# A change to a kernel

A Trainium2 kernel in Tile. Each change is traced through the code before it is run; then its result is given, and at the end why.

## The inputs

From the reference program:

~~~python
D_MODEL = 1024
BATCH = 1
SEQ = 512
DEPTH = 1
HEAD_DIM = 64
BLK = 128
RMS_EPS = 1e-6
NSA_HEADS = 8
NSA_KV_GROUPS = 2
NSA_CMP_LEN = 32
NSA_CMP_STRIDE = 16
NSA_CMP_HIDDEN = 256
NSA_SLC_LEN = 64
NSA_N_SEL = 16
NSA_WINDOW = 512
DIL_CONFIGS = ((128, 1), (512, 4), (2048, 16))
DIL_HEADS_PER_GROUP = 4
DIL_HEADS = DIL_HEADS_PER_GROUP * len(DIL_CONFIGS)
D_FF = ((8 * D_MODEL // 3 + 127) // 128) * 128
Q_NSA = NSA_HEADS * HEAD_DIM
KV_NSA = NSA_KV_GROUPS * HEAD_DIM
GATE_NSA = NSA_HEADS * 3
QKV_DIL = DIL_HEADS * HEAD_DIM
IN_DIM = Q_NSA + 6 * KV_NSA + GATE_NSA + 3 * QKV_DIL + 2 * D_MODEL
DIL_OUT = DIL_HEADS_PER_GROUP * HEAD_DIM
kernel_name = "hybrid_nsa_dilated_macaron_block"
_drawn_inputs = setup_inputs
def setup_inputs(seed: int = 0) -> dict:
    key = jax.random.key(seed)
    ks = iter(jax.random.split(key, 32))
    def w(shape, fan_in):
        return jax.random.normal(next(ks), (DEPTH,) + shape, jnp.float32) * fan_in ** -0.5
    def gain():
        return 1.0 + 0.01 * jax.random.normal(next(ks), (DEPTH, D_MODEL), jnp.float32)
    inp = {}
    inp["x"] = jax.random.normal(next(ks), (BATCH, SEQ, D_MODEL), jnp.float32)
    inp["ffn1_pre"] = gain()
    inp["ffn1_post"] = gain()
    inp["ffn1_w_gate"] = w((D_MODEL, D_FF), D_MODEL)
    inp["ffn1_w_up"] = w((D_MODEL, D_FF), D_MODEL)
    inp["ffn1_w_down"] = w((D_FF, D_MODEL), D_FF)
    inp["mix_pre"] = gain()
    inp["mix_post"] = gain()
    inp["w_in"] = w((D_MODEL, IN_DIM), D_MODEL)
    inp["nsa_pe_k"] = 0.1 * jax.random.normal(next(ks), (DEPTH, NSA_CMP_LEN, HEAD_DIM), jnp.float32)
    inp["nsa_w_ck1"] = w((NSA_CMP_LEN * HEAD_DIM, NSA_CMP_HIDDEN), NSA_CMP_LEN * HEAD_DIM)
    inp["nsa_w_ck2"] = w((NSA_CMP_HIDDEN, HEAD_DIM), NSA_CMP_HIDDEN)
    inp["nsa_pe_v"] = 0.1 * jax.random.normal(next(ks), (DEPTH, NSA_CMP_LEN, HEAD_DIM), jnp.float32)
    inp["nsa_w_cv1"] = w((NSA_CMP_LEN * HEAD_DIM, NSA_CMP_HIDDEN), NSA_CMP_LEN * HEAD_DIM)
    inp["nsa_w_cv2"] = w((NSA_CMP_HIDDEN, HEAD_DIM), NSA_CMP_HIDDEN)
    inp["w_nsa_o"] = w((Q_NSA, D_MODEL), Q_NSA)
    inp["w_dil_o"] = w((DIL_OUT, D_MODEL), DIL_OUT)
    inp["w_mix_out"] = w((D_MODEL, D_MODEL), D_MODEL)
    inp["ffn2_pre"] = gain()
    inp["ffn2_post"] = gain()
    inp["ffn2_w_gate"] = w((D_MODEL, D_FF), D_MODEL)
    inp["ffn2_w_up"] = w((D_MODEL, D_FF), D_MODEL)
    inp["ffn2_w_down"] = w((D_FF, D_MODEL), D_FF)
    return inp
def setup_inputs(seed=0):
    import zlib
    import numpy as np
    out = dict(_drawn_inputs(seed))
    spreads = {}
    factors = {'ffn1_pre': 6.258,
     'ffn1_post': 8.0,
     'mix_pre': 5.249,
     'mix_post': 47.695,
     'nsa_pe_k': 8.0,
     'ffn2_pre': 64.0,
     'ffn2_post': 64.0,
     'nsa_pe_v': 8.0}
    for name, (base, spread) in spreads.items():
        noise = np.random.default_rng([zlib.crc32(name.encode()), seed]).standard_normal(out[name].shape)
        drawn = base * np.exp(spread * noise) if base else spread * noise
        out[name] = __import__('jax').numpy.asarray(drawn.astype(out[name].dtype))
    for name, factor in factors.items():
        out[name] = (out[name] * factor).astype(out[name].dtype)
    return out
~~~

## The kernel

This version passes the check below. Parts that the changes do not touch are left out, as marked.

~~~python
from contextlib import ExitStack
import concourse.bass as bass
import concourse.tile as tile
from concourse import mybir
from concourse.masks import make_identity
F32 = mybir.dt.float32
F32R = mybir.dt.float32r
BF16 = mybir.dt.bfloat16
I32 = mybir.dt.int32
AF = mybir.ActivationFunctionType
OP = mybir.AluOpType
AX = mybir.AxisListType
PSUM = bass.MemoryType.PSUM
P = 128
D = 1024
S = 512
KT = D // P
NT = S // P
DFF = 2816
NF = DFF // P
MIX_TAIL = 8
BUSY = 19
RESET = 4
PLAIN = 2
AHEAD = 2
STAGED = 5
SHIFT = 48
KEEP = 4
X_TAGS = ("of", "of") + ("CB",) * 9
SUMS = [(p,) for p in range(11)] + [(11, 12)]
GATES_AHEAD = 4
LAG = 2
EPS = 1e-6
NCMP = 31
FILL = 1e36
FLOOR = 1e32
C_Q, C_KC, C_VC, C_KS, C_VS, C_KW, C_VW, C_G = 0, 512, 640, 768, 896, 1024, 1152, 1280
C_QD, C_KD, C_VD, C_GA = 1304, 2072, 2840, 3608
SLOTS = dict(x=8, Q=4, KA=4, KB=4, V=4, W=2, SP=11, PT=8, of=2, ring=3, CB=1, dm=1)
E_TAGS = ["Q"] * 4 + ["KA"] * 4 + ["KB"] * 4 + ["x"] * 8 + ["of"] * 2
LATER = 3
LATER_TAGS = ["KB"] * 4 + ["x"] * 4, ["KA"] * 2 + ["of"] * 2 + ["x"] * 4 + ["KB"] * 4 + ["x"] * 3 + ["SP"]
T_TAGS = ["SP"] * 11 + ["dm"]
SPLIT_TAGS = dict(X=["Q"] * 4 + ["KA"] * 2, O=["V"] * 4 + ["KA"] * 2 + ["KB"] * 4 + ["PT"] * 8 + ["W"] * 2 + ["CB", "ring"],
                  Y=["Q"] * 4 + ["KA"] * 2 + ["SP"] * 6)
HOLD_TAGS = ["SP"] * 8 + ["Q"] * 4
PS_BUFS = dict(S=3, T=2, V=1, F=2)
PS_TAGS = [t for t in PS_BUFS for _ in range(PS_BUFS[t])]
AFTER_FFN, AFTER_MIX = ("SS", "FF", "SS", "TT"), ("SS", "TT", "FF", "SV")
class Layer:
    def __init__(self, ctx, tc, a):
        self.tc, self.nc, self.a = tc, tc.nc, a
        self.pool = ctx.enter_context(tc.tile_pool(name="sb", bufs=1))
        self.psum = ctx.enter_context(tc.tile_pool(name="ps", bufs=1, space=PSUM))
        self.nps = 0
        self.half = []
        self.layout()
        self.consts()
    def layout(self):
        for tag, shape, bufs in (("mhalf", [P, 1], 1), ("mark", [P, 1], 1), ("gcol", [P, KT], 1), ("ssum", [P, NT], 1)):
            self.sbt(tag, shape, bufs=bufs)
        for tag in ("x", "V", "PT", "W", "ring", "CB", "Q", "KA", "KB", "of"):
            self.slot(tag)
        self.wide()
        self.raw_tile([2, D])
        self.sbt("tmp", [P, D], bufs=2)
        self.wpair([2 * S])
        self.x_pair(0)
        self.slot("SP")
        self.slot("dm")
    def x_pair(self, shift):
        t = self.sbt("xhl", [P, 2 * KT * S + SHIFT], F32R)
        t = t[:, shift:shift + 2 * KT * S].rearrange("p (m k c) -> p m k c", m=2, k=KT)
        return t[:, 0], t[:, 1]
    def wide(self, dt=F32):
        return self.pool.tile([P, 2 * S], dt, name="CP_s", tag="CP", bufs=2)
    def slot(self, tag, dt=F32, shape=(P, S)):
        if tag == "CP":
            if not self.half:
                t = self.wide(dt)
                self.half = [t[:, S:]]
                return t[:, :S]
            return self.half.pop()
        return self.pool.tile(list(shape), dt, name=tag + "_s", tag=tag, bufs=SLOTS[tag])
    def sbt(self, tag, shape, dt=F32, bufs=1):
        return self.pool.tile(list(shape), dt, name=tag + "_t", tag=tag, bufs=bufs)
    def bank(self, tag=None):
        if tag is None:
            tag = PS_TAGS[self.nps % 8]
            self.nps += 1
        return self.psum.tile([P, S], F32, name="pb_" + tag, tag="p" + tag, bufs=PS_BUFS[tag])
    def consts(self):
        nc, a = self.nc, self.a
        self.ident = self.sbt("ident", [P, P])
        make_identity(nc, self.ident)
        self.mhalf = self.sbt("mhalf", [P, 1])
        nc.vector.memset(self.mhalf, -0.5)
    def raw(self, src, shape):
        r = self.pool.tile([P] + list(shape), F32, name="raw", tag="raw", bufs=3)
        self.nc.sync.dma_start(r, src)
        return r
    def wpair(self, shape):
        n = 1
        for s in shape:
            n *= s
        out = []
        for tag in ("whi", "wlo"):
            w = self.pool.tile([P, 1024], F32R, name=tag, tag=tag, bufs=3)[:, :n]
            if len(shape) == 2:
                w = w.rearrange("p (a b) -> p a b", b=shape[1])
            out.append(w)
        return out
    def split(self, dsthi, dstlo, src):
        self.last_cast = self.nc.scalar.copy(dsthi, src).ins
        self.last_sub = self.nc.vector.tensor_sub(dstlo, src, dsthi.bitcast(F32)).ins
    def wslots(self, src, tag):
        out = [], []
        for h in range(2):
            w = [self.slot(tag, F32R).rearrange("p (k f) -> p k f", k=4) for _ in range(2)]
            self.split(w[0], w[1], src[:, 4 * h:4 * h + 4])
            for o, v in zip(out, w):
                o.extend(v[:, k] for k in range(4))
        return out
    def ktiles(self, w):
        return [[v[:, k] for k in range(KT)] for v in w]
    def wsplit(self, src, shape):
        hi, lo = self.wpair(shape)
        self.split(hi, lo, src)
        return hi, lo
    def mm3(self, out, lhi, llo, rhi, rlo, start, stop, skip=False):
        mm = self.nc.tensor.matmul
        mm(out, lhi, rhi, start=start, stop=False, skip_group_check=skip)
        mm(out, lhi, rlo, start=False, stop=False, skip_group_check=skip)
        self.last_mm = mm(out, llo, rhi, start=False, stop=stop, skip_group_check=skip).ins
    def meansq(self, src, n, f=1.0, scale=None):
        junk = self.sbt("junk", [P, S], BF16)
        s = self.sbt("ss", [P, 1], bufs=8)
        self.nc.scalar.activation(junk[:, :n], src, AF.Square, scale=f * D ** -0.5 if scale is None else scale, accum_out=s)
        return s
    def rstd(self, parts, f=1.0):
        nc = self.nc
        eps = f * f * EPS
        v = self.sbt("rs", [P, 1], bufs=4)
        if len(parts) == 2:
            nc.vector.tensor_scalar(v, parts[0], parts[1], eps, op0=OP.add, op1=OP.add)
        else:
            nc.vector.tensor_scalar(v, parts[0], eps, None, op0=OP.add)
        r = self.sbt("rs2", [P, 1], bufs=4)
        nc.gpsimd.tensor_tensor(out=r, in0=v, in1=self.mhalf, op=OP.pow)
        return r
    def gains(self, vecs):
        out = []
        for v in vecs:
            gs = [self.slot("CP") for _ in range(2)] if v is not None else None
            for h in range(2 if gs else 0):
                self.nc.sync.dma_start(gs[h], v[h * S:(h + 1) * S].partition_broadcast(P))
            out.append(gs)
        return out
    def row_spread(self, v, tags):
        nc = self.nc
        ones = self.sbt("ones", [1, P])
        nc.vector.memset(ones, 1.0)
        out = []
        for h in range(2):
            row = self.slot("SP")[0:1]
            nc.scalar.dma_start(row, v[h * S:(h + 1) * S].unsqueeze(0))
            b = self.bank(tags[h])
            nc.tensor.matmul(b, ones, row, start=True, stop=True)
            out.append(b)
        return out
    def new_xT(self, shift):
        self.xht, self.xlt = self.x_pair(shift)
        self.xh = [self.xht[:, k] for k in range(KT)]
        self.xl = [self.xlt[:, k] for k in range(KT)]
    def squares(self, t):
        return [self.meansq(x, S) for x in self.x[2 * t:2 * t + 2]]
    def norm_steps(self, t, pre, tags):
        nc = self.nc
        xn = self.sbt("tmp", [P, D], bufs=2)
        c = slice(t * P, (t + 1) * P)
        xh, xl = self.xht, self.xlt
        pt = {}
        def scale(h, r):
            hc = slice(h * S, (h + 1) * S)
            nc.vector.scalar_tensor_tensor(xn[:, hc], self.x[2 * t + h], r, pre[h], op0=OP.mult, op1=OP.mult)
        def transpose(h):
            pt[h] = self.bank(tags[h])
            for j in range(4):
                nc.tensor.transpose(pt[h][:, j * P:(j + 1) * P], xn[:, (4 * h + j) * P:(4 * h + j + 1) * P], self.ident)
        def cast(h):
            self.last_cast = nc.scalar.copy(xh[:, 4 * h:4 * h + 4, c], pt[h].rearrange("p (j c) -> p j c", j=4)).ins
        def rest(h):
            ks = slice(4 * h, 4 * h + 4)
            nc.vector.tensor_sub(xl[:, ks, c], pt[h].rearrange("p (j c) -> p j c", j=4), xh[:, ks, c].bitcast(F32))
        return scale, transpose, cast, rest
    def norm_T(self, t, pre, tags, sq=None):
        r = self.rstd(sq or self.squares(t))
        scale, transpose, cast, rest = self.norm_steps(t, pre, tags)
        for h in range(2):
            scale(h, r)
        def transposes():
            for h in range(2):
                transpose(h)
                cast(h)
                rest(h)
        return transposes
    def down(self, acts, wload, nk, tail, tags, post, finish):
        nc = self.nc
        gain = None
        self.pending = []
        ms0, y0 = [], []
        for d in range(2):
            banks = [self.bank(tag) for tag in ("STFV", "STFS")[d]]
            held = []
            def mm(t, k, w):
                c = slice(t * P, (t + 1) * P)
                hi, lo = acts[k]
                self.mm3(banks[t], hi[:, c], lo[:, c], w[0], w[1], k == 0, k == nk - 1)
            for k0 in range(0, nk, 2):
                src = wload(d, k0)
                if d == 1 and k0 >= nk - tail:
                    for j in range(2):
                        w = [self.slot(tags.pop(0), F32R) for _ in range(2)]
# ... lines 224 to 230 left out
            if d == 0:
                gain = post()
                for t in range(NT):
                    ms0.append(self.meansq(banks[t], S))
                    nc.vector.tensor_mul(banks[t], banks[t], gain[0][0])
                    y0.append(banks[t])
                continue
            for t in range(NT):
                for k, w in held:
                    mm(t, k, w)
                if t in (1, 2) and self.pending:
                    self.pending.pop(0)()
                r = self.rstd([ms0[t], self.meansq(banks[t], S)])
                y1 = self.slot("ring")
                nc.vector.tensor_mul(y1, banks[t], gain[0][1])
                for x, y in ((self.x[2 * t], y0[t]), (self.x[2 * t + 1], y1)):
                    nc.vector.scalar_tensor_tensor(x, y, r, x, op0=OP.mult, op1=OP.add)
                finish(t, gain[1])
    def ring_of(self, gu, wd, td, tiles, loaded):
        NP = NF // 2
        self.order = [((h, p, f), gu[h, p, f]) for p in range(NP) for f in range(2) for h in range(2)][loaded:]
        for name, w in (("B11", wd[0, 0]), ("T2", td[0]), ("T3", td[3]), ("T1", td[2]), ("B21", wd[1, 0]), ("B22", wd[1, 1]),
                        ("T4", td[1])):
            self.order += [((name, k), w[:, k:min(k + 2, NP)]) for k in range(0, NP, 2)]
        self.blocks_of = {}
        self.spare = []
        for t in tiles:
            for f in range(2):
                self.refill(t[:, f])
    def spares(self):
        for _ in range(2):
            self.spare.append(self.wide())
            self.refill(self.spare[-1])
    def refill(self, v):
        if self.order and not (len(self.order[0][0]) == 2 and any(v is u for u in self.spare)):
            key, src = self.order.pop(0)
            dst = v
            if len(key) == 2:
                dst = v[:, :src.shape[1] * S].rearrange("p (k d) -> p k d", d=S)
            self.last_refill = self.nc.sync.dma_start(dst, src).ins
            self.blocks_of[key] = v
    def raw_tile(self, shape):
        return self.pool.tile([P] + list(shape), F32, name="raw", tag="raw", bufs=3)
    def ffn(self, gu, wd, td, post, finish, xsrc, aside=None, opened=None):
        nc = self.nc
        NP = NF // 2
        later = LATER if opened else NP
        chains = {}
        def blk(p, h, f):
            return self.blocks_of[h, p, f]
        def view(w):
            return [w[:, n * S:(n + 1) * S].rearrange("p (k f) -> p k f", k=4) for n in range(2)]
        def entry(src, slots=False):
            if slots:
                hi, lo = [], []
                for n in range(2):
                    w = [self.slot("SP", F32R) for _ in range(2)]
                    self.split(w[0], w[1], src[:, n * S:(n + 1) * S])
                    for o, v in zip((hi, lo), w):
                        o.append(v.rearrange("p (k f) -> p k f", k=4))
                return hi, lo
            return [view(w) for w in self.wsplit(src, [D])]
        def mms(w, h, n, b, lo=0, hi=S):
            c = slice(lo, hi)
            for j in range(4):
                k = 4 * h + j
                self.mm3(b[:, c], w[0][n][:, j], w[1][n][:, j], self.xh[k][:, c], self.xl[k][:, c], k == 0, k == KT - 1)
        def weight_sums(p):
            put = nc.gpsimd.dma_start
            add = lambda dst, src: put(dst, src, accum_op=OP.add)
            part = lambda q, e, h: wd[e, h, :, q]
            new, one, two = p < NP, 0 <= p - 1 < NP, 0 <= p - 2
            if new:
                chains[p] = r = [self.slot("PT") for _ in range(2)]
                for e in range(2):
                    put(r[e], part(p, e, 1))
            if one:
                add(chains[p - 1][0], part(p - 1, 1, 1))
            if two:
                add(chains[p - 2][0], part(p - 2, 1, 0))
            if new:
                add(r[1], part(p, 0, 1))
                add(r[0], part(p, 0, 0))
            if one:
                put(td[0, :, p - 1], chains[p - 1][0])
            if two:
                put(td[1, :, p - 2], chains[p - 2][0])
            if new:
                for e in range(2):
                    put(td[2 + e, :, p], r[e])
        e_tags, t_tags = list(E_TAGS), list(T_TAGS)
        row = opened["row"] if opened else None
        E = []
        kept = {}
        def swiglu(dst, g, u, c):
            if row is not None:
                nc.vector.tensor_mul(g, g, row[:, c])
            nc.scalar.activation(dst, g, AF.Silu)
            nc.vector.tensor_mul(dst, dst, u)
        def sums(p, ev, od):
            h = slice(0, 256), slice(256, 512)
            x, y = self.slot(X_TAGS[p] if opened else "CB" if p < KEEP else "PT"), self.slot("ring")
            nc.vector.tensor_sub(x[:, h[0]], ev[:, h[1]], od[:, h[1]])
            nc.vector.tensor_sub(x[:, h[1]], ev[:, h[0]], ev[:, h[1]])
            nc.vector.tensor_sub(ev[:, h[1]], x[:, h[0]], ev[:, h[0]])
            nc.vector.tensor_add(y[:, 0:256], od[:, h[0]], ev[:, h[1]])
            with self.tc.issue_after(self.last_refill):
                nc.sync.dma_start(self.odram[p], od)
                if opened or p < KEEP:
                    nc.sync.dma_start(self.sxdram[p], x)
                else:
                    kept[p] = x
                nc.sync.dma_start(self.ydram[p // 2][:, h[p % 2]], y[:, 0:256])
            E.append(ev)
            if opened:
                sums_behind(ev[:, 0:1], p + 1)
        def split_even(p):
            if p < later:
                hi, lo = [self.slot(e_tags.pop(0), F32R) for _ in range(2)]
                self.split(hi, lo, E[p])
                E[p] = hi, lo
        def sums_behind(src, n):
            mark = self.sbt("mark", [P, 1])
            behind = nc.gpsimd.tensor_copy(mark, src).ins
            with self.tc.issue_after(behind):
                for q in SUMS[n]:
                    weight_sums(q)
        banks = dict(opened["banks"]) if opened else {}
        if opened:
            tops = opened["tops"]
            sums_behind(row[:, 0:1], 0)
        else:
            ents = []
            self.ring_of(gu, wd, td, [self.raw_tile([2, D]) for _ in range(3)], 0)
            for f in range(2):
                for h in range(2):
                    w = entry(blk(0, h, f), len(ents) == 3)
                    self.refill(blk(0, h, f))
                    ents.append(w)
                    for n in range(2):
                        if h == 0:
                            banks[f, n] = self.bank("TTFS"[2 * f + n])
                        mms(w, h, n, banks[f, n], 0, 2 * P)
                    if len(ents) in (2, 3) and self.pending:
                        self.pending.pop(0)()
            self.spares()
            self.nps = 7
            for f in range(2):
                for h in range(2):
                    for n in range(2):
                        mms(ents[2 * f + h], h, n, banks[f, n], 2 * P, S)
        def entered(p, h, f):
            w = entry(blk(p, h, f))
            self.last_w = w[0][1]
            self.refill(blk(p, h, f))
            return w
        for p in range(PLAIN):
            acts = []
            for f in range(2):
                key = 2 * p + f
                if p:
                    ws = [None if (key, 0) in banks and h == 0 else entered(p, h, f) for h in range(2)]
                    bs = [banks[key, n] if (key, n) in banks else self.bank() for n in range(2)]
                    for h in range(2):
                        for n in range(2):
                            if ws[h]:
                                mms(ws[h], h, n, bs[n])
                else:
                    bs = [banks[f, n] for n in range(2)]
                act = self.slot("W" if f else "ring")
                swiglu(act, bs[0], bs[1], slice(0, S))
                acts.append(act)
            sums(p, *acts)
            if p == 0 and not opened:
                tops = self.token_sums(t_tags)
            split_even(p)
        t4 = tops["T4"]
        for m in range(len(t4)):
            n = 4 // len(t4)
            c = slice(m * n, m * n + n), slice(256, 512)
            self.split(self.xht[:, c[0], c[1]], self.xlt[:, c[0], c[1]], t4[m])
        tops.update(T4=self.xop(0, 256), B11=self.xop(0, 0), B21=self.xop(4, 0), B22=self.xop(4, 256))
        def product(w, top, b, start):
            for n in range(2):
                for j in range(4):
                    self.mm3(b[:, n * 256:(n + 1) * 256], w[0][n][:, j], w[1][n][:, j], tops[top][0](j), tops[top][1](j),
                             start and n == 0 and j == 0, False, True)
        state = {}
        def prep(p, name):
            st = state.setdefault(p, {})
            if name == "P1":
                src = blk(p, 0, 0)
            elif name == "P2":
# ... lines 424 to 433 left out
                src = blk(p, 0, 1)
            elif name == "P4":
                src = blk(p, 1, 1)
            else:
                src = blk(p, 1, 0)
                nc.vector.tensor_sub(src, src, st["s"][1])
            st[name] = entry(src)
            if name == "P6":
                nc.vector.tensor_sub(blk(p, 0, 1), blk(p, 0, 0), blk(p, 0, 1))
                self.refill(blk(p, 0, 0))
            elif name in ("P7", "P4", "P3"):
                self.refill(src)
        def run(p, name):
            st = state[p]
            w = st.pop(name)
            bank, top = dict(P1="XB11", P2="YB21", P6="XT2", P5="ZT1", P7="XT3", P4="XT4", P3="ZB22")[name][0:1], \
                dict(P1="B11", P2="B21", P6="T2", P5="T1", P7="T3", P4="T4", P3="B22")[name]
            start = name in ("P1", "P2", "P5")
            if start:
                st[bank] = self.bank()
            with self.tc.issue_after(self.last_mm):
                if p == PLAIN and name == "P1":
                    for _ in range(RESET):
                        nc.tensor.matmul(st[bank][:, 0:256], self.last_w[:, 0], self.last_w[:, 2:4].rearrange("p k f -> p (k f)"), start=True, stop=True)
                product(w, top, st[bank], start)
        def finished(i, p, name):
            st = state[p]
            t0, t1 = slice(0, 256), slice(256, 512)
            if name in ("P1", "P6", "P7"):
                v = self.slot("V")
                nc.scalar.copy(v, st["X"])
                st[name + "c"] = v
            if name in ("P2", "P7") and "od" not in st:
                st["ev"] = self.slot(LATER_TAGS[0][p - later] if p >= later else "ring")
                st["od"] = self.slot("W")
            if name == "P2":
                v = st["P1c"]
                nc.vector.tensor_add(v, st["Y"], v)
                swiglu(st["ev"][:, t0], v[:, t0], v[:, t1], t0)
            elif name == "P7":
                nc.vector.tensor_add(v, st["Z"], v)
                swiglu(st["od"][:, t1], v[:, t0], v[:, t1], t1)
            elif name == "P4":
                b = st["X"]
                swiglu(st["od"][:, t0], b[:, t0], b[:, t1], t0)
            elif name == "P3":
                v = st["P6c"]
                nc.vector.tensor_add(v, st["Z"], v)
                swiglu(st["ev"][:, t1], v[:, t0], v[:, t1], t1)
                ev, od = st["ev"], st["od"]
                late.extend(((i + (5 if p == NP - 2 else 1), lambda: sums(p, ev, od)), (i + (5 if p == NP - 2 else 3), lambda: split_even(p))))
                del state[p]
        todo = [(PLAIN, "P1")]
        for p in range(PLAIN, NP):
            if p + 1 < NP:
                todo += [(p, n) for n in ("P2", "P6", "P5", "P7")] + [(p + 1, "P1"), (p, "P4"), (p, "P3")]
            else:
                todo += [(p, n) for n in ("P6", "P5", "P7", "P2", "P4", "P3")]
        done, first = 0, {}
        late = []
        def do_late(i):
            while late and late[0][0] <= i:
                with self.tc.issue_after(self.last_sub):
                    late.pop(0)[1]()
        for i, (p, name) in enumerate(todo):
            while done < len(todo) and done <= i + AHEAD:
                with self.tc.issue_after(self.last_sub) if done else ExitStack():
                    prep(*todo[done])
                done += 1
            do_late(i)
            run(p, name)
            if p == NP - 1 and name in ("P4", "P3"):
                k0 = 2 * len(first)
                r = self.blocks_of.pop(("B11", k0))
                with self.tc.issue_after(self.last_sub):
                    first[k0] = self.wsplit(r.rearrange("p (k d) -> p k d", d=S), [2, S])
                self.refill(r)
            finished(i, p, name)
        do_late(len(todo) + 3)
        self.ffn_down(first, E, later, kept, wd, td, post, finish, xsrc, aside, opened)
    def xop(self, k, c):
        return [lambda j, v=v: v[k + j][:, c:c + 256] for v in (self.xh, self.xl)]
    def keep_sum(self, tags, parts):
        out = [], []
        for t in parts:
            w = [self.slot(tags.pop(0), F32R).rearrange("p (j c) -> p j c", j=2) for _ in range(2)]
            self.split(w[0], w[1], t)
            for o, v in zip(out, w):
                o.append(v)
        return [lambda j, v=v: v[j // 2][:, j % 2] for v in out]
# ... lines 524 to 527 left out
        def diff(dst, a, b):
            part = lambda v, k: v[:, k[0]:k[0] + 4, k[1]].bitcast(F32)
            if isinstance(b, tuple):
                t = self.sbt("tmp", [P, 4, 256], bufs=2)
                nc.vector.tensor_sub(t, part(self.xlt, a), part(self.xlt, b))
                nc.vector.tensor_sub(dst, part(self.xht, a), part(self.xht, b))
            else:
                t = part(self.xlt, a)
                nc.vector.tensor_sub(dst, part(self.xht, a), b)
            nc.vector.tensor_add(dst, dst, t)
        def keep(name, t):
            out[name] = self.keep_sum(tags, [t[:, 0:2], t[:, 2:4]])
# ... lines 540 to 556 left out
        def diff(k, c, b):
            t = new()
            for j in range(4):
                nc.vector.scalar_tensor_tensor(t[j // 2][:, j % 2], xt[k + j][:, c], g[:, k + j:k + j + 1], b(j),
                                               op0=OP.mult, op1=OP.subtract)
            return t
        def less(a, b):
            t = new()
            for j in range(4):
                nc.vector.tensor_sub(t[j // 2][:, j % 2], a(j), b(j))
            return t
# ... lines 568 to 580 left out
    def ffn_down(self, first, E, later, kept, wd, td, post, finish, xsrc, aside, opened):
        nc = self.nc
        NP = NF // 2
        tags = {n: list(v) for n, v in SPLIT_TAGS.items()}
        xh, xl = self.x_pair(0)
# ... lines 586 to 588 left out
        def stage(n):
            for _ in range(n):
                if srcs:
                    nm, i = srcs.pop(0)
                    t = self.slot("SP")
                    d = {"X": self.sxdram, "O": self.odram, "Y": self.ydram}[nm][i]
                    c = slice(0, 256) if nm == "Y" and 2 * i + 1 == NP else slice(0, S)
                    nc.sync.dma_start(t[:, c], d[:, c])
                    staged[nm, i] = t, c
        def split_next(nm):
# ... lines 599 to 611 left out
            parts[nm].append((hi, lo))
        def product(a, wname, banks, start, stop, side=None, tail=0, keep=None, between=None, ahead=None):
            held = []
            def mm(t, k, w):
                hi, lo = a(k, t)
                self.mm3(banks[t], hi, lo, w[0], w[1], start and k == 0, stop and k == NP - 1, True)
            for k0 in range(0, NP, 2):
                m = min(2, NP - k0)
                r = self.blocks_of.pop((wname, k0), None)
                src = r is not None and r[:, :m * S].rearrange("p (k d) -> p k d", d=S)
                if keep and k0 + m > NP - tail:
                    for j in range(m):
                        w = [self.slot(keep.pop(0), F32R) for _ in range(2)]
                        self.split(w[0], w[1], src[:, j])
                        held.append((k0 + j, w))
                    self.refill(r)
                    if side:
                        side(k0 + m - 1)
                    continue
                if r is None:
                    hi, lo = first.pop(k0)
                else:
                    hi, lo = self.wsplit(src, [m, S])
                    self.refill(r)
                if ahead:
                    with self.tc.issue_after(self.last_sub):
                        ahead(k0)
                for j in range(m):
                    k = k0 + j
                    if k >= NP - tail:
                        held.append((k, (hi[:, j], lo[:, j])))
                    else:
                        for t in range(2):
                            mm(t, k, (hi[:, j], lo[:, j]))
                    if side:
                        side(k)
            for t in range(2):
                for n, (k, w) in enumerate(held):
                    mm(t, k, w)
                    if t and n == 2 and between:
                        between(1)
                if t == 0 and between:
                    between(0)
        def half(lst, off):
            return lambda k, t: [v[:, off + t * P:off + (t + 1) * P] for v in lst[k]]
        def quarter(k, t):
            o = (k % 2) * 256 + t * P
            return [v[:, o:o + P] for v in parts["Y"][k // 2]]
        e_tags = list(LATER_TAGS[1])
        def halves_of(k0):
            for k in range(max(later, k0 + 2), min(k0 + 4, NP)):
                hi, lo = [self.slot(e_tags.pop(0), F32R) for _ in range(2)]
                self.split(hi, lo, E[k])
                E[k] = hi, lo
# ... lines 666 to 693 left out
        def square(t, y):
            return self.meansq(y, S, 2.0, scale=opened["cols"][:, t:t + 1] if opened else None)
        def factor(t, parts):
            r = self.rstd(parts, 2.0)
            if opened:
                nc.vector.tensor_mul(r, r, opened["rs"][:, t:t + 1])
            return r
        def scaled(t, h, y):
            ms[t, h] = square(t, y)
            nc.vector.tensor_mul(y, y, gain[0][h])
        def update(t, ys, r=None):
            if r is None:
                r = factor(t, [ms[t, 0], ms[t, 1]])
            for h in range(2):
                x = self.x[2 * t + h]
                nc.vector.scalar_tensor_tensor(x, ys[h], r, x, op0=OP.mult, op1=OP.add)
# ... lines 710 to 714 left out
        def settle(k):
            if k == 3:
                scaled(1, 1, d[1])
                for t in range(2):
                    update(t, (a[t], d[t]))
            elif k == 5:
                for t in range(2):
                    finish(t, gain[1])
        def between(t):
            if t == 0:
                scaled(2, 0, c[0])
            if self.pending:
                self.pending.pop(0)()
# ... lines 728 to 734 left out
    def wcols(self, segs):
        w = self.a["w_in"][0]
        n = sum(s[1] for s in segs)
        r = self.pool.tile([P, KT, n], F32, name="raw", tag="raw", bufs=3)
        o = 0
        for c, m in segs:
            self.nc.sync.dma_start(r[:, :, o:o + m], w[:, c:c + m].rearrange("(k p) f -> p k f", p=P))
            o += m
        return r
    def proj_T(self, src, bank=None, part=None, w=None):
        if w is None:
            w = [[v[:, k] for k in range(KT)] for v in self.wsplit(src, [KT, P])]
        if bank is None:
            bank = self.bank("F")
        c = slice(*(part or (0, S)))
        for k in range(KT):
            self.mm3(bank[:, c], w[0][k], w[1][k], self.xh[k][:, c], self.xl[k][:, c], k == 0, k == KT - 1)
        return bank, w
# ... lines 753 to 765 left out
    def q_parts(self, b, perm):
        nc = self.nc
        q0, q1 = self.slot("Q", F32R), self.slot("Q", F32R)
        nc.scalar.mul(q0[0:64], perm(b[0:64]), 0.125)
        nc.scalar.mul(q1[64:128], perm(b[64:128]), 0.125)
        nc.vector.scalar_tensor_tensor(q0[64:128], perm(b[0:64]), 0.125, q0[0:64].bitcast(F32), op0=OP.mult, op1=OP.subtract)
        nc.vector.scalar_tensor_tensor(q1[0:64], perm(b[64:128]), 0.125, q1[64:128].bitcast(F32), op0=OP.mult, op1=OP.subtract)
        return q0, q1
    def scores(self, out, q, ka, kb, half, qc, kc):
        mm = self.nc.tensor.matmul
        mm(out, q[:, qc], ka[:, kc], start=True, stop=False)
        mm(out, q[:, qc], kb[half][:, kc], start=False, stop=True)
    def softmax_rows(self, p, s, w, st_m, st_d):
        nc = self.nc
        nc.vector.tensor_tensor_reduce(p, s, w, -1.0, FLOOR, OP.add, OP.min, st_m)
        nc.scalar.activation(p, p, AF.Exp, bias=st_m, scale=-1.0, accum_out=st_d)
# ... lines 782 to 795 left out
    def positions(self):
        nc = self.nc
        pe = self.slot("SP")
        nc.sync.dma_start(pe[0:16, 0:P], self.a["nsa_pe_k"][0].rearrange("(j r) d -> j (r d)", r=2))
        nc.sync.dma_start(pe[16:32, 0:P], self.a["nsa_pe_v"][0].rearrange("(j r) d -> j (r d)", r=2))
        b = self.bank("T")
        nc.tensor.transpose(b[:, 0:32], pe[0:32, 0:P], self.ident[0:32, 0:32])
        self.pe = self.sbt("pe", [P, 2, 16])
        nc.vector.tensor_copy(self.pe, b[:, 0:32].rearrange("p (a j) -> p a j", a=2))
    def block_rows(self, b):
        nc = self.nc
        kc = [self.slot("SP") for _ in range(2)]
        for g in range(2):
            rows = b[64 * g:64 * g + 64]
            nc.scalar.copy(kc[g][0:64], rows)
            nc.vector.tensor_copy(kc[g][64:128, 0:S - 1], rows[:, 1:S])
        return kc
# ... lines 813 to 828 left out
    def w_cmp(self, which):
        return self.a["nsa_w_ck1" if which == 0 else "nsa_w_cv1"][0].rearrange("(j p) n -> p j n", p=P)
    def hidden_early(self, which):
        r = self.raw(self.w_cmp(which)[:, 0:8], [8, 256])
        out = []
        for i in range(0, 8, 2):
            hi, lo = [self.slot("x", F32R).rearrange("p (j n) -> p j n", j=2) for _ in range(2)]
            self.split(hi, lo, r[:, i:i + 2])
            out.extend((hi[:, j], lo[:, j]) for j in range(2))
        return out
# ... lines 839 to 853 left out
    def gelu(self):
        nc = self.nc
        m = 2 * NCMP
        x, u1 = self.slot("SP")[0:m], self.slot("SP")[0:m]
        nc.scalar.copy(x, self.hid[64:64 + m])
        nc.vector.tensor_add(x, self.hid[0:m], x)
        nc.scalar.activation(u1, x, AF.Square)
        nc.vector.tensor_scalar(u1, u1, 0.044715, 1.0, op0=OP.mult, op1=OP.add)
        nc.vector.tensor_mul(u1, u1, x)
        nc.scalar.activation(u1, u1, AF.Tanh, scale=0.7978845608028654)
        nc.vector.scalar_tensor_tensor(u1, u1, 1.0, x, op0=OP.add, op1=OP.mult)
        return u1
# ... lines 866 to 902 left out
    def v_weights(self, n=280):
        nc = self.nc
        ws = []
        w = self.a["w_in"][0].rearrange("(k p) f -> p k f", p=P)
        for k0, nk in ((0, 3), (3, 3), (6, 2)):
            r = self.pool.tile([P, nk, n], F32, name="raw", tag="raw", bufs=3)
            o = 0
            for c, m in ((C_VS, P), (C_VW, P), (C_G, 24)):
                nc.sync.dma_start(r[:, :, o:o + m], w[:, k0:k0 + nk, c:c + m])
                o += m
            ws.append(self.wsplit(r, [nk, n]))
        return ws
    def v_nsa(self, ws, n=280):
        nc = self.nc
        self.vn = []
# ... lines 918 to 932 left out
    def gated(self, d, n, g):
        nc = self.nc
        nc.vector.tensor_scalar(d, d, 1e-30, None, op0=OP.max)
        nc.vector.reciprocal(d, d)
        nc.vector.tensor_mul(d, d, g)
# ... lines 938 to 968 left out
    PLACE = {3: (0, 0), 2: (1, 0), 0: (1, 384), 1: (2, 0)}
    TPLACE = {0: (0, 0), 1: (1, 0), 3: (1, 384), 2: (2, 0)}
    def hb_scores(self, q, ka, kb, half, w):
        st = self.sbt("st", [P, 2, NT], bufs=4)
# ... lines 973 to 1012 left out
    def hb_values(self, probs, br, half, out, first):
        for kk in range(NT):
            v = self.vn[kk][:, 2 * br + half].rearrange("p h d -> p (h d)")
            for pi, pp in enumerate(probs[kk]):
                self.nc.tensor.matmul(out[:, kk * P:S], v, pp, start=first and kk == 0 and pi == 0, stop=False,
                                      skip_group_check=True)
    def fold(self, dst, half, top, bot):
        nc = self.nc
        rows = slice(64 * half, 64 * half + 64)
        far, near = (bot, top) if half == 0 else (top, bot)
        nc.scalar.copy(dst[rows], far)
        nc.vector.tensor_add(dst[rows], near, dst[rows])
# ... lines 1025 to 1050 left out
        qs, cmps, ws, live = {}, {}, {}, {}
# ... lines 1052 to 1111 left out
    def merge_unit(self, u):
        if u % 2 == 0:
            self.mraw = self.wcols([(C_GA + u * P, 2 * P)])
        b, _ = self.proj_T(self.mraw[:, :, (u % 2) * P:(u % 2 + 1) * P])
        s = self.slot("ring")
        self.nc.scalar.copy(s, b)
        self.nc.sync.dma_start(self.gdram[u], s)
# ... lines 1119 to 1225 left out
        def keep(b, g, t):
            v = self.slot(vtags[4 * g + t], F32R).rearrange("p (n h d) -> p n h d", n=4, h=2)
            src = b.rearrange("p (n d) -> p n d", n=4)
            nc.scalar.copy(v[:, :, 0], src)
            nc.vector.tensor_sub(v[:, :, 1], src, v[:, :, 0].bitcast(F32))
            return v
        r = self.wcols([(C_VD, 256)])
        ws = [self.wsplit(r[:, 4 * u:4 * u + 4], [4, 256]) for u in range(2)]
# ... lines 1234 to 1242 left out
        banks = [self.bank(tag) for tag in "SSTT"]
# ... lines 1244 to 1255 left out
        def value(g, t, hh):
            return vt[g][t][:, hh].rearrange("p h d -> p (h d)")
# ... lines 1258 to 1328 left out
    def mixer(self, post, finish, sums):
# ... lines 1330 to 1335 left out
        def fill(n):
            def f():
                for _ in range(n):
                    u = next(units, None)
                    if u is not None:
                        self.merge_unit(u)
            return f
        count = [0]
        def fill_half():
            count[0] += 1
            if count[0] % 3 == 2:
                fill(1)()
# ... lines 1348 to 1355 left out
        def load_gates(d):
            if d < KT:
                gates.append([self.slot("KB" if d < 2 else "SP") for _ in range(2)])
                for g, u in zip(gates[d], (d, 8 + d)):
                    nc.sync.dma_start(g, self.gdram[u])
        for d in range(GATES_AHEAD):
            load_gates(d)
        for d in range(KT):
            if d % 2 == 0:
                r = self.pool.tile([P, 4, 256], F32, name="raw", tag="raw", bufs=3)
# ... lines 1366 to 1390 left out
        def wload(d, k0):
            if k0 % 4 == 0:
                raw["r"] = self.raw(wm[k0 * P:(k0 + 4) * P, d * S:(d + 1) * S].rearrange("(a p) d -> p a d", p=P), [4, S])
            return raw["r"][:, k0 % 4:k0 % 4 + 2]
        self.load_x(self.xdram)
        self.down(ys, wload, KT, MIX_TAIL, ["SP"] * 11 + ["CB"] + ["KB"] * 4, post, finish)
    def load_x(self, src):
        self.x = []
        for t in range(NT):
            for h in range(2):
                x = self.slot("x")
                self.nc.sync.dma_start(x, src[t * P:(t + 1) * P, h * S:(h + 1) * S])
                self.x.append(x)
    def opening(self, gu, wd, td):
        nc, a = self.nc, self.a
        ET = mybir.EngineType
# ... lines 1407 to 1409 left out
        self.new_xT(SHIFT)
        xh, xl = self.xh, self.xl
        def lw(eng, k, n):
            eng.dma_start(raw[k // 4][:, k % 4:k % 4 + n], a["w0"][k * P:(k + n) * P].rearrange("(n p) f -> p n f", p=P))
        lw(nc.scalar, 0, 1)
        for k in range(KT):
            nc.sync.dma_start(xt[k], a["xt"][k * P:(k + 1) * P])
            if k == 0:
# ... lines 1418 to 1421 left out
        def rows(t):
            xn.append(self.sbt("tmp", [P, D], bufs=2))
            nc.sync.dma_start(xn[t], a["x"][0][t * P:(t + 1) * P])
# ... lines 1425 to 1430 left out
        nc.gpsimd.memset(ones, 1.0)
        banks = [self.bank(t) for t in "TTFSFS"]
        rowb = self.bank("V")
        ss = self.sbt("ssum", [P, NT])
        rs = self.sbt("srt", [P, NT])
        cols = self.sbt("scol", [P, NT])
        with self.tc.manual_schedule(engines={ET.Activation, ET.DVE, ET.PE}):
            nc.scalar.mul(rs[:, 0:1], self.mhalf, self.mhalf)
            for i in range(BUSY):
                nc.tensor.transpose(rowb[:, (i % 4) * P:(i % 4 + 1) * P], self.ident, self.ident)
            w = None
            for k in range(KT):
                if k % 2 == 0:
                    w = [v.rearrange("p (j f) -> p j f", j=2) for v in self.wpair([2 * S])]
# ... lines 1445 to 1447 left out
                if k == 0:
                    nc.vector.tensor_copy(hi, src)
                nc.scalar.mul(xh[k], xt[k], g)
                if k:
                    nc.scalar.copy(hi, src)
                nc.vector.scalar_tensor_tensor(xl[k], xt[k], g, xh[k].bitcast(F32), op0=OP.mult, op1=OP.subtract)
                nc.vector.tensor_sub(lo, src, hi.bitcast(F32))
                if k % 2:
                    self.refill(raw[k // 4].rearrange("p (a b) s -> p a (b s)", a=2)[:, (k // 2) % 2])
                    if k < 4:
                        rows(2 + k // 2)
                for i, (l, r) in enumerate(((hi, xh[k]), (hi, xl[k]), (lo, xh[k]))):
                    for b in range(4):
                        c = slice(b * P, (b + 1) * P)
                        nc.tensor.matmul(banks[b], l[:, c], r, start=k == 0 and i == 0, stop=k == KT - 1 and i == 2)
            self.spares()
            def square(t):
                nc.scalar.activation(xn[t], xn[t], AF.Square, scale=D ** -0.5, accum_out=ss[:, t:t + 1])
# ... lines 1466 to 1468 left out
            for k in range(4):
                nc.scalar.mul(xt[k], xt[k], gcol[:, k:k + 1])
            next(sums)
            square(1)
            w = self.wsplit(third[:, 0], [D])
            self.refill(third[:, 0])
            next(sums)
            square(2)
            next(sums)
            square(3)
            nc.vector.tensor_scalar(ss, ss, EPS, None, op0=OP.add)
            nc.gpsimd.tensor_tensor(out=rs, in0=ss, in1=self.mhalf.to_broadcast([P, NT]), op=OP.pow)
            next(sums)
            diag = self.slot("W")
            for t in range(NT):
                nc.vector.tensor_scalar(diag[:, t * P:(t + 1) * P], self.ident, rs[:, t:t + 1], None, op0=OP.mult)
            nc.vector.tensor_scalar(cols, rs, 2.0 * D ** -0.5, None, op0=OP.mult)
            next(sums)
            for n in range(2):
                for k in range(4):
                    c = slice((4 * n + k) * P, (4 * n + k + 1) * P)
                    self.mm3(banks[4 + n], w[0][:, c], w[1][:, c], xh[k], xl[k], k == 0, False)
            nc.tensor.matmul(rowb, ones, diag, start=True, stop=True)
            row = self.slot("PT")
            nc.scalar.copy(row, rowb)
        self.pending = []
        self.nps = 0
        keys = [(f, n) for f in range(3) for n in range(2)]
        return dict(banks=dict(zip(keys, banks)), row=row, rs=rs, cols=cols, tops=tops)
    def run(self, out):
        nc, a = self.nc, self.a
        self.xdram = self.tc.dram_tile([S, D], F32, name="xdram")
        self.x2dram = self.tc.dram_tile([S, D], F32, name="x2dram")
        NP = NF // 2
        td = [self.tc.dram_tile([4, P, NP, S], F32, name=f"tdram{i}") for i in range(2)]
        self.odram = self.tc.dram_tile([NP, P, S], F32, name="odram")
        self.sxdram = self.tc.dram_tile([NP, P, S], F32, name="sxdram")
        self.ydram = self.tc.dram_tile([(NP + 1) // 2, P, S], F32, name="ydram")
        opened = self.opening(a["gu1"], a["d1"], td[0])
        def boundary(post, pre, store, tags=None, shift=0):
            def load():
                return self.gains((post, pre))
            def finish(t, gain):
                if store is not None:
                    for h in range(2):
                        nc.sync.dma_start(store[t * P:(t + 1) * P, h * S:(h + 1) * S], self.x[2 * t + h])
                if pre is not None:
                    if t == 0:
                        self.new_xT(shift)
                    self.pending.append(self.norm_T(t, gain, tags[t]))
            return load, finish
        self.ffn(a["gu1"], a["d1"], td[0],
                 *boundary(a["ffn1_post"][0], a["mix_pre"][0], self.xdram, AFTER_FFN), a["x"][0], self.distances, opened)
        self.mixer(*boundary(a["mix_post"][0], a["ffn2_pre"][0], self.x2dram, AFTER_MIX, SHIFT),
                   lambda m: [self.table_sums(a["d2"], td[1], b, m - b) for b in range(0, NP, 3)])
        self.ffn(a["gu2"], a["d2"], td[1],
                 *boundary(a["ffn2_post"][0], None, out), self.x2dram)
_INS = ['x', 'ffn1_post',
# ... lines 1527 to 1529 left out
def build(tc, *aps):
    with ExitStack() as ctx:
        layer = Layer(ctx, tc, dict(zip(_INS, aps)))
        layer.run(aps[len(_INS)][0])
def kernel(**inputs):
    import numpy as np
    import concourse.bacc as bacc
    from concourse.bass_utils import run_bass_kernel_spmd
    nc = bacc.Bacc("TRN2", target_bir_lowering=False, num_devices=1)
    arrays, args = {}, []
    inputs = dict(inputs)
    inputs["xt"] = np.asarray(inputs["x"])[0].T
    inputs["g0"] = np.asarray(inputs["ffn1_pre"])[0].reshape(KT, P).T
    pairs = {}
    for i in (1, 2):
        ws = [np.asarray(inputs[f"ffn{i}_w_{n}"])[0].reshape(2, 4, P, NF // 2, 2, P) for n in ("gate", "up")]
        pairs[i] = np.stack(ws, axis=0).transpose(1, 4, 5, 3, 0, 2, 6)
        inputs[f"gu{i}"] = pairs[i].reshape(2, NF // 2, 2, P, D)
        down = np.asarray(inputs[f"ffn{i}_w_down"])[0].reshape(NF // 2, 2, P, 2, S)
        inputs[f"d{i}"] = down.transpose(1, 3, 2, 0, 4)
    inputs["w0"] = pairs[1][:, 0].transpose(0, 4, 2, 1, 3, 5).reshape(D, S)
    for name in _INS:
        a = np.ascontiguousarray(inputs[name])
        arrays[f"in_{name}_dram"] = a
        args.append(nc.dram_tensor(f"in_{name}_dram", a.shape, mybir.dt.from_np(a.dtype), kind="ExternalInput").ap())
    args.append(nc.dram_tensor("out_0_dram", (1, S, D), F32, kind="ExternalOutput").ap())
    with tile.TileContext(nc) as tc:
        build(tc, *args)
    r = run_bass_kernel_spmd(nc, [arrays], core_ids=[0])
    return r.results[0]["out_0_dram"]
~~~

## The check

Each version is built for the chip and then run in the instruction-level simulator with its race detector on. The run must end, and the outputs must be finite and agree with the reference within bounds. A version can fail by a data race, a semaphore race, a deadlock, NaN or inf, wrong values, a read of memory that it has not written, or a refusal by the build. The simulator fills memory that was never written with NaN and refuses most reads of bytes that still belong to an earlier tile. Tile gives a tile its slot at its first write; tiles of one tag take their slots in the order in which the code first writes them, while other ready work may be reordered; a deadlock over slots is found when the kernel is built. The race detector takes semaphore waits and drains, with what follows from them, as order. Queue order serves between TensorE's matmuls and transposes, except in the row-tile case below; on another engine it does not order a compute instruction's write after an earlier compute instruction's read, whatever the distance. It also counts as data races, when nothing orders them, two engines on one PSUM bank and 32-partition quadrant, reads included; two matmuls from different row tiles of one tiling mode into one bank and quadrant; and two Pool instructions in which different Q7 cores both read or both write the same 16 partitions, the cores being counted from each operand's start partition. A wait on an engine's compute instruction covers its earlier compute instructions. Most reads of SBUF or PSUM bytes last written under another tensor's name are refused, padding included.

## Change 1, to the kernel above

~~~diff
--- before.py
+++ after.py
@@ -127,6 +127,9 @@
         hi, lo = self.wpair(shape)
         self.split(hi, lo, src)
         return hi, lo
+    def reset(self, b):
+        for _ in range(RESET):
+            self.nc.tensor.matmul(b[:, 0:256], self.last_w[:, 0], self.last_w[:, 2:4].rearrange("p k f -> p (k f)"), start=True, stop=True)
     def mm3(self, out, lhi, llo, rhi, rlo, start, stop, skip=False):
         mm = self.nc.tensor.matmul
         mm(out, lhi, rhi, start=start, stop=False, skip_group_check=skip)
@@ -295,6 +298,12 @@
             for j in range(4):
                 k = 4 * h + j
                 self.mm3(b[:, c], w[0][n][:, j], w[1][n][:, j], self.xh[k][:, c], self.xl[k][:, c], k == 0, k == KT - 1)
+        def mms2(w, h, n, b):
+            for j in range(4):
+                k = 4 * h + j
+                for m in range(2):
+                    c = slice(256 * m, 256 * m + 256)
+                    self.mm3(b[:, c], w[0][n][:, j], w[1][n][:, j], self.xh[k][:, c], self.xl[k][:, c], k == 0 and m == 0, k == KT - 1, True)
         def weight_sums(p):
             put = nc.gpsimd.dma_start
             add = lambda dst, src: put(dst, src, accum_op=OP.add)
@@ -385,16 +394,19 @@
             self.refill(blk(p, h, f))
             return w
         for p in range(PLAIN):
-            acts = []
+            acts, fresh = [], []
             for f in range(2):
                 key = 2 * p + f
                 if p:
                     ws = [None if (key, 0) in banks and h == 0 else entered(p, h, f) for h in range(2)]
-                    bs = [banks[key, n] if (key, n) in banks else self.bank() for n in range(2)]
+                    bs = [banks[key, n] for n in range(2)] if (key, 0) in banks else fresh or [self.bank() for _ in range(2)]
                     for h in range(2):
                         for n in range(2):
                             if ws[h]:
-                                mms(ws[h], h, n, bs[n])
+                                if opened and f == 0 and n == 0:
+                                    fresh.extend(self.bank() for _ in range(2))
+                                    self.reset(fresh[0])
+                                mms2(ws[h], h, n, bs[n])
                 else:
                     bs = [banks[f, n] for n in range(2)]
                 act = self.slot("W" if f else "ring")
@@ -452,9 +464,8 @@
             if start:
                 st[bank] = self.bank()
             with self.tc.issue_after(self.last_mm):
-                if p == PLAIN and name == "P1":
-                    for _ in range(RESET):
-                        nc.tensor.matmul(st[bank][:, 0:256], self.last_w[:, 0], self.last_w[:, 2:4].rearrange("p k f -> p (k f)"), start=True, stop=True)
+                if p == PLAIN and name == "P1" and not opened:
+                    self.reset(st[bank])
                 product(w, top, st[bank], start)
         def finished(i, p, name):
             st = state[p]
@@ -1487,7 +1498,7 @@
             for n in range(2):
                 for k in range(4):
                     c = slice((4 * n + k) * P, (4 * n + k + 1) * P)
-                    self.mm3(banks[4 + n], w[0][:, c], w[1][:, c], xh[k], xl[k], k == 0, False)
+                    self.mm3(banks[4 + n], w[0][:, c], w[1][:, c], xh[k], xl[k], k == 0, False, True)
             nc.tensor.matmul(rowb, ones, diag, start=True, stop=True)
             row = self.slot("PT")
             nc.scalar.copy(row, rowb)
~~~

### Trace

1. The hunks in order.
 - Hunk 1 adds `reset(b)`: RESET = 4 matmuls with `start=True, stop=True` into `b[:, 0:256]`, reading `self.last_w`.
 - Hunk 2 adds `mms2`: like `mms`, but each k is issued over two 256-column halves of a bank, with start only at `k == 0 and m == 0` and skip True.
 - Hunk 3, the plain loop at p = 1: a list `fresh`, a new choice of `bs`, a `reset` in the opened case at f = 0, and `mms` replaced by `mms2`.
 - Hunk 4, `run`: the reset at (PLAIN, "P1") now happens only when not opened.
 - Hunk 5, the opening: the `mm3` into `banks[4 + n]` gets skip True.
 - PSUM tags S, T and F are touched, with the whi/wlo tiles as operands. No SBUF tag gains a tile.

2. Names and shapes in `reset`. `self.last_w = w[0][1]` is set in `entered`, where `entry` returns `[view(w) for w in self.wsplit(src, [D])]`. So `w[0]` is the list of two hi views and `w[0][1]` is [P, 4, 128] in F32R. `last_w[:, 0]` is [128, 128], and `last_w[:, 2:4]` flattens to [128, 256]. The output is 128 partitions by 256 fp32, which is 1 KiB of a 2 KiB bank. Both operands have one dtype, and SBUF operands with a PSUM output suit TensorE.

3. Is `last_w` set before the opened reset reads it? In the opened case `keys` covers f = 0..2 and n = 0..1, so `banks` holds (2,0) and (2,1). At p = 1, f = 0, key = 2: `ws` is `[None, entered(1, 1, 0)]`, because the None condition needs h == 0. The list is complete before the h/n loops begin, so `last_w` is the hi part of block (1,1,0), written by `split`. In the second FFN the read stays in `run`, after `entered` has run four times at p = 1. Each read follows its write under the same tile.

4. Loop trips, opened, p = 1.
 - f = 0: `bs = [banks[2,0], banks[2,1]]`. h = 0 is skipped because `ws[0]` is None. At h = 1, n = 0 the condition `opened and f == 0 and n == 0` holds: `fresh` gets two banks, `reset(fresh[0])` is issued, then `mms2(ws[1], 1, 0, bs[0])`. At n = 1 only `mms2` is issued. The extend happens once, so `fresh` has length 2.
 - f = 1: key 3 is not in `banks`, `fresh` is non-empty, so `bs = fresh`. Both `ws` entries exist, f is not 0, and four `mms2` calls follow.
 
 At p = 0 `fresh` is not used.

5. Loop trips, not opened, p = 1. `banks` holds only f = 0 and 1. At f = 0 the key (2,0) is absent, `fresh or [...]` evaluates the new list of two banks, and `fresh` itself stays empty. At f = 1 two further banks are drawn. That is four calls to `bank()`, as before the change.

6. PSUM slots in the opened case: can `fresh[0]` wait for something behind it? The opening takes tags "TTFSFS" plus V for `rowb`, so S holds two tiles: `banks[3]` = (1,1) and `banks[5]` = (2,1). `self.nps = 0` at the end of the opening, and `PS_TAGS` begins S, S, S. `fresh[0]` is the third S tile of three and has a free slot. `fresh[1]` is the fourth; its first write, the f = 1 product, needs `banks[3]` released. `banks[3]` is last read by `swiglu` at p = 0, f = 1, which depends on nothing from p = 1. First writes run `fresh[0]` (by reset), then `fresh[1]`, which matches tag order. The following `st[bank] = self.bank()` starts from nps = 2 as it did. No cycle of waits arises here.

7. Accumulation bits on `banks[4 + n]`. The opening writes all 512 columns of each bank at k = 0 with start, then k = 1..3 without. `mms2` at h = 1 has k = 4..7, so `k == 0 and m == 0` is never true and both halves add where the bit is set. The Trainium skill's PSUM page says a matmul without the first flag accumulates on set bits, so the sum over k = 0..7 is complete in both halves.

8. Accumulation bits on a bank from `fresh` or `bank()`. At h = 0, j = 0, m = 0 the first matmul starts: it clears the bits of the whole 2 KiB bank on all four quadrants and writes columns 0..255. The two others of `mm3` add. At m = 1 start is False, the bits of 256..511 are clear, so the first matmul overwrites and the next two add. At k = 1 (middle) and k = 7 (last) everything adds. Would a start at m = 1 have been needed? It would clear m = 0's bits, and the printed condition avoids that.

9. What of the data that `reset` left in `fresh[0][:, 0:256]`? The start matmul of `mms2` clears the bits and overwrites exactly those columns. Columns 256..511 are overwritten through cleared bits. The four `start=True` matmuls act only on that bank, so they do not clear the bits of the open sums in `banks[2, n]`, which lie in other tiles and therefore other banks.

10. Could the scheduler put an m = 1 matmul before the m = 0 start, which would then clear its bits? Both first matmuls read the same lhi and the same `xh[k]`, differing only in columns. In the opened case `xh[k]` is written whole. In the second FFN the columns are written for t = 0, 1 before t = 2, 3 in code order, and the p = 0 products, which precede in code, already read all columns of every k. Thus the m = 0 start is ready no later than its m = 1 partner and is earlier in the code; bank-level dependencies inside a tile keep it there as well. The reset overlaps the m = 0 start's columns, so its place before it is fixed by a write-after-write dependency.

11. The group check. The opening's group now carries skip on every matmul, and all of its continuations in `mms2` pass True for skip. Nothing unskipped touches `banks[4 + n]`. `reset` is unskipped but self-closed by start and stop. `product` already fills banks whose skipped groups never stop, and `finished` reads them out. Both sides, the full-width opening and its half-width continuation, carry the skip flag.

12. Races. The reset is TensorE only, and `fresh[0]` is first touched by another engine in `swiglu` at f = 1, after the `mms2` writes that Tile orders before it. `mms2` reads `xh` columns 256..511, and after the loop `self.split(self.xht[...], self.xlt[...], t4[m])` writes those. The write-after-read pair is on tracked tiles, so Tile emits the wait. All matmuls use the full 128-row array, so no row tiles differ.

13. The weight slots. whi and wlo have 3 buffers. In the opened case the last reader of block (1,1,0)'s hi is now reset or its `mms2`, both issued at once, so its release comes no later than its product. In the second FFN the late reset still reads the last entered tile after three preps; it depends only on that tile and the new bank, not on the third prep, so the third prep's slot wait resolves. Removing the opened reset from `run` takes no wait with it: `product` still sits under `issue_after(self.last_mm)`, with `last_mm` set by `mms2` through `mm3`.

14. Weighing. Parts of the opening and of `token_sums` are left out, but they do not decide any step. The riskiest new access is the start-less m = 1 write into a fresh bank. It closes on `k == 0 and m == 0`, since that start clears the bits of the whole bank beforehand. The second risk is the group check's view of mixed group widths, which the skip flags cover. The forecast is that the version passes.

Verdict before the run: it passes the check (chance of passing: 88 in 100).

### Result

The version passed the check. It also gave the right result on a Trainium2 chip.

## Why change 1 passed

A near version read memory that it had not written, or went out of bounds:

~~~text
RuntimeError: Attempt to read data for psum tensor pb_S_460 (id: 9) accessed memory that's potentially conflicting with
  - pb_S_137 (line 91, 
~~~

From that version to this one:

~~~diff
--- before.py
+++ after.py
@@ -304,6 +304,5 @@
                 for m in range(2):
                     c = slice(256 * m, 256 * m + 256)
-                    with self.tc.issue_after(self.last_mm):
-                        self.mm3(b[:, c], w[0][n][:, j], w[1][n][:, j], self.xh[k][:, c], self.xl[k][:, c], k == 0 and m == 0, k == KT - 1, True)
+                    self.mm3(b[:, c], w[0][n][:, j], w[1][n][:, j], self.xh[k][:, c], self.xl[k][:, c], k == 0 and m == 0, k == KT - 1, True)
         def weight_sums(p):
             put = nc.gpsimd.dma_start
@@ -396,17 +395,16 @@
             return w
         for p in range(PLAIN):
-            acts = []
+            acts, fresh = [], []
             for f in range(2):
                 key = 2 * p + f
                 if p:
                     ws = [None if (key, 0) in banks and h == 0 else entered(p, h, f) for h in range(2)]
-                    bs = [banks[key, n] if (key, n) in banks else self.bank() for n in range(2)]
+                    bs = [banks[key, n] for n in range(2)] if (key, 0) in banks else fresh or [self.bank() for _ in range(2)]
                     for h in range(2):
                         for n in range(2):
                             if ws[h]:
                                 if opened and f == 0 and n == 0:
-                                    for m in range(2):
-                                        banks[key + 1, m] = self.bank()
-                                    self.reset(banks[key + 1, 0])
+                                    fresh.extend(self.bank() for _ in range(2))
+                                    self.reset(fresh[0])
                                 mms2(ws[h], h, n, bs[n])
                 else:
~~~

The easiest place to break is the bank that the opened case draws early for key 3. The near version stored it in `banks[key + 1, m]`. At p = 1, f = 1 the test `None if (key, 0) in banks and h == 0` then found key 3 and dropped h = 0, a test meant for banks the opening had already half summed. Only h = 1 (k = 4..7) ran, so `k == 0 and m == 0` never started the sum.

`fresh[0]`'s counterpart still had reset's starts, which clear the bank's bits. The second bank had none. By the PSUM page of the Trainium skill, its first matmul without the first flag adds to what an earlier matmul left. That is a read of an earlier tile's bytes, which the check refuses. The message names `pb_S_460` and `pb_S_137`; that `pb_S_460` is the second bank is likely, since both early banks take tag S and only the second had no start (`self.nps = 0`, PS_TAGS opening S, S, S).

In this version `fresh` is a separate list, so `banks` keeps only f = 0..2. Key 3 enters both halves, h = 0 starts both banks, and all eight k are summed. The removed `issue_after` orders instructions; it adds no missing start.

The trace in hindsight. The forecast was right. Step 4 decided it: "key 3 is not in `banks`", so "Both `ws` entries exist", and step 8 shows the start that h = 0 then supplies. As to step 10, between two TensorE instructions on one bank of a tile Tile gives queue order only, and that order keeps the m = 0 start first; it is also ready no later than its m = 1 partner and stands earlier in the code. Step 14 ranked the start-less m = 1 write as the riskiest, whereas the near run broke on the start missing altogether; step 4 had closed that without naming the danger of sharing the dictionary. The pass settles the open doubts in the check: slot order in step 6, the skip flags in step 11 and the late reset in step 13. The right result on a chip is reported separately. Step 6's claim of a free third S slot rests partly on left-out opening lines.

To carry over. When a change draws PSUM banks ahead of use, check whether the container holding them is also tested elsewhere as a sign that part of the sum is done; trace each bank to its own first start matmul, since a reset of one bank does nothing for its partner.
